# A change to a kernel

A Trainium2 kernel in raw Bass. Each change is traced through the code before it is run; then its result is given, and at the end why.

## The inputs

From the reference program:

~~~python
D_MODEL = 1024
BATCH = 1
SEQ = 512
DEPTH = 2
GRID_W = 64
CTX_LEN = 256
N_MIXERS = 4
N_MOD = 9
EPS = 1e-6
ROPE_BASE = 10000.0
Q_BLOCK = 128
NEG_INF = -1e30
D_FF = 2816
POOL_WINDOWS = (2, 4, 8, 16)
POOL_GROUPS = len(POOL_WINDOWS)
POOL_G = D_MODEL // POOL_GROUPS
DIFF_HEADS = 8
DIFF_DH = D_MODEL // (2 * DIFF_HEADS)
MLA_HEADS = 16
MLA_Q_RANK = 384
MLA_KV_RANK = 256
MLA_NOPE = 64
MLA_ROPE = 32
MLA_V = D_MODEL // MLA_HEADS
NA_HEADS = 16
NA_DH = D_MODEL // NA_HEADS
NA_KH = 8
NA_KW = 16
kernel_name = 'hybrid_interleaved_dit_ctx_prefix'
_drawn_inputs = setup_inputs
def setup_inputs(seed: int = 0) -> dict:
    key = jax.random.key(seed)
    ks = iter(jax.random.split(key, 40))
    D = D_MODEL
    def nrm(shape, s):
        return jax.random.normal(next(ks), shape, jnp.float32) * s
    def gain(shape):
        return 1.0 + nrm(shape, 0.05)
    nA, nB, nC, nD = (n_layers_of(m) for m in range(N_MIXERS))
    return {
        'x': nrm((BATCH, SEQ, D), 1.0),
        'c': nrm((BATCH, D), 1.0),
        'ctx': nrm((BATCH, CTX_LEN, D), 1.0),
        'c_ctx': nrm((D,), 1.0),
        'ada_w': nrm((DEPTH, D, N_MOD * D), 0.5 * D ** -0.5),
        'ada_b': nrm((DEPTH, N_MOD * D), 0.02),
        'norm_g': gain((DEPTH, 3, D)),
        'ffn_w_in': nrm((DEPTH, 2, D, 2 * D_FF), D ** -0.5),
        'ffn_w_out': nrm((DEPTH, 2, D_FF, D), D_FF ** -0.5),
        'pool_w': nrm((nA, POOL_GROUPS, POOL_G, POOL_G), POOL_G ** -0.5),
        'pool_b': nrm((nA, POOL_GROUPS, POOL_G), 0.02),
        'pool_scale': gain((nA, D)),
        'diff_w_qkv': nrm((nB, D, 3 * D), D ** -0.5),
        'diff_qk_g': gain((nB, 2, DIFF_DH)),
        'diff_lambda': nrm((nB, 4, DIFF_DH), 0.1),
        'diff_sub_g': gain((nB, 2 * DIFF_DH)),
        'diff_w_o': nrm((nB, D, D), D ** -0.5),
        'mla_w_dq': nrm((nC, D, MLA_Q_RANK), D ** -0.5),
        'mla_q_g': gain((nC, MLA_Q_RANK)),
        'mla_w_uq': nrm((nC, MLA_Q_RANK, MLA_HEADS * (MLA_NOPE + MLA_ROPE)), MLA_Q_RANK ** -0.5),
        'mla_w_dkv': nrm((nC, D, MLA_KV_RANK + MLA_ROPE), D ** -0.5),
        'mla_kv_g': gain((nC, MLA_KV_RANK)),
        'mla_w_ukv': nrm((nC, MLA_KV_RANK, MLA_HEADS * (MLA_NOPE + MLA_V)), MLA_KV_RANK ** -0.5),
        'mla_qk_g': gain((nC, 2, MLA_NOPE + MLA_ROPE)),
        'mla_w_o': nrm((nC, MLA_HEADS * MLA_V, D), (MLA_HEADS * MLA_V) ** -0.5),
        'na_w_qkv': nrm((nD, D, 3 * D), D ** -0.5),
        'na_qk_g': gain((nD, 2, NA_DH)),
        'na_rpb': nrm((nD, NA_HEADS, 2 * NA_KH - 1, 2 * NA_KW - 1), 0.5),
        'na_w_o': nrm((nD, D, D), D ** -0.5),
    }
def setup_inputs(seed=0):
    import zlib
    import numpy as np
    out = dict(_drawn_inputs(seed))
    spreads = {}
    factors = {'pool_b': 8.0,
     'pool_scale': 3.896,
     'diff_qk_g': 7.379,
     'diff_lambda': 3.151,
     'diff_sub_g': 5.537}
    for name, (base, spread) in spreads.items():
        noise = np.random.default_rng([zlib.crc32(name.encode()), seed]).standard_normal(out[name].shape)
        drawn = base * np.exp(spread * noise) if base else spread * noise
        out[name] = jnp.asarray(drawn.astype(out[name].dtype))
    for name, factor in factors.items():
        out[name] = (out[name] * factor).astype(out[name].dtype)
    return out
~~~

## The kernel

This version passes the check below. Parts that the changes do not touch are left out, as marked.

~~~python
from contextlib import ExitStack
import numpy as np
import concourse.bass as bass
from concourse import mybir
F32 = mybir.dt.float32
F32R = mybir.dt.float32r
BF16 = mybir.dt.bfloat16
ALU = mybir.AluOpType
ACT = mybir.ActivationFunctionType
AX = mybir.AxisListType
P = 128
D = 1024
DC = D // P
NL, NX = 512, 256
NT = NL + NX
GRID_W = 64
D_FF = 2816
FC = D_FF // P
# ... lines 19 to 25 stand in the diff
EPS = 1e-6
WINDOWS = (2, 4, 8, 16)
PAD = max(WINDOWS) // 2
HALO = PAD
BAND = P + 2 * HALO
HEADS = 8
DH = D // (2 * HEADS)
DV = 2 * DH
TT = NT // P
QT = NL // P
SECOND_SKIP = HEADS * NL + 4 * QT * DH + 2 * TT * NL + TT * DV + 4 * NT + 2 * NL + 2 * NT + TT * DV + TT * 3 * DV + NT
# ... lines 37 to 44 stand in the diff
HK = DC // 2
Q = HK * P
PAIR_BLK = FFN_PAIRS[0] + 1 + BLK_PAIRS[1]
PAIR_WO = PAIR_BLK + BLK_PAIRS[2]
PAIR_FFN = (0, FFN_PAIRS[0] + 1, PAIR_BLK, PAIR_WO + OUT_PAIRS)
# ... lines 50 to 53 left out
ADA_CH = 3
ADA_COLS = ADA_CH * P
ADA_N = MODC // ADA_CH
ADA_FIRST = 2 * DC // ADA_CH
GROUPS = DC // 2
# ... lines 59 to 65 stand in the diff
HALF_AT = {1: (0, 0), 2: (0, 1), 4: (1, 0), 5: (1, 1)}
FIRST_AT = {2: 0, 5: 1}
OTHER_AT = {3: 0, 6: 1}
LOAD_AT = {3: 1}
PARTS3 = 3
SUM_LAG = 2
def parts_of(k):
    return [(q, f0, kp, f0 + OUT_PAIRS * q, k not in BLKS and f0 + kp == FC) for q, (f0, kp) in enumerate(FFN_PARTS[k])]
# ... lines 74 to 78 left out
def ada_unit(k, n, layer):
    if layer == 1:
        return n + ADA_FIRST
    return n - ADA_L0 if k == 0 else n + sum(ADA_L1[:k])
def spans(k, before, start, end, lag=1):
# ... lines 84 to 89 left out
def build(nc, x, ctx_in, c, c_ctx, ada_w, ada_b, norm_g, w_in, w_out, pool_w, pool_b, pool_scale,
          w_qkv, qk_g, lam_p, sub_g, w_o, rope, edge, ident_in, out):
    stack = ExitStack()
    with stack:
        def sb(name, shape, dt=F32, on=stack):
            return on.enter_context(nc.sbuf_tensor(name, shape, dt))
        def sem(name):
            return stack.enter_context(nc.semaphore(name))
        xT = sb("xT", [P, DC, NT])
        late = ExitStack()
        ostage = sb("ostage", [P, QT, D], F32, late)
        late.close()
# ... lines 102 to 104 left out
        again = ExitStack()
        w_again = sb("w_again", [P, 2, KMAX * P], F32R, again)
        again.close()
# ... lines 108 to 137 left out
        ovar = sb("ovar", [P, QT])
        orms = sb("orms", [P, QT])
        edge_sb = sb("edge_sb", [P, len(WINDOWS), 4, PAD])
        ffn = ExitStack()
# ... lines 142 to 147 stand in the diff
        b_lo = sb("b_lo", [P, KP, NT], F32R, blk)
        s_part = sb("s_part", [P, 5, HK, HN], F32R, blk)
        s_skip = sb("s_skip", [P, 2 * NT], F32, blk)
        s_last = sb("s_last", [P, HK, HN], F32R, blk)
# ... lines 152 to 156 left out
        blk.close()
        ahead = ExitStack()
# ... lines 159 to 162 left out
        ahead.close()
        head = ExitStack()
# ... lines 165 to 168 left out
        head.close()
        sums = ExitStack()
        sums_skip = sb("sums_skip", [P, 4 * NT], F32, sums)
        s4_f32 = sb("s4_f32", [P, HK, HN], F32, sums)
        sums_gap = sb("sums_gap", [P, 2 * NT], F32, sums)
        sum_f32 = sb("sum_f32", [P, 4, 2, HN], F32, sums)
        sums.close()
        setup = ExitStack()
# ... lines 177 to 181 left out
        setup.close()
        rounded = ExitStack()
        first_view = sb("first_view", [P, GROUPS, DC, 2, 2 * P], F32R, rounded)
        rounded.close()
        tokens_in = ExitStack()
        tokens_skip = sb("tokens_skip", [P, GROUPS // 2, DC, 2, 2 * P], F32, tokens_in)
        xstage = sb("xstage", [P, TT, D], F32, tokens_in)
        tokens_in.close()
        pool = ExitStack()
        usb = sb("usb", [P, 2, TT, 2 * P], F32, pool)
        pool.close()
        attn = ExitStack()
# ... lines 194 to 210 left out
        attn.close()
        second = ExitStack()
        second_skip = sb("second_skip", [P, SECOND_SKIP], F32, second)
        second_raw = sb("second_raw", [P, 2, DC // 2 * P], F32, second)
        second.close()
        rest = ExitStack()
        rest_skip = sb("rest_skip", [P, SECOND_SKIP], F32, rest)
        second_rest = sb("second_rest", [P, 2, DC // 2 * P], F32R, rest)
        rest.close()
        wo_late = ExitStack()
# ... lines 221 to 224 left out
        wo_late.close()
        over = ExitStack()
        stack.enter_context(over)
        a_hold = sb("a_hold", [P, 2 * FP * NT], F32, over)
        bands = ExitStack()
        band_ends = sb("band_ends", [P, 2, len(WINDOWS), P + HALO], F32, bands)
        edge_cols = sb("edge_cols", [P, 2, len(WINDOWS), PAD], F32, bands)
        bands.close()
        sil = sb("sil", [P, NT])
        prod = sb("prod", [P, NT])
        ada = ExitStack()
        ada_raw = sb("ada_raw", [P, 2, DC // 2, ADA_COLS], F32, ada)
        ada_acc = sb("ada_acc", [P, 2, ADA_COLS], F32, ada)
        ada.close()
        sq = sb("sq", [P, 2, NT])
# ... lines 240 to 242 left out
        wins = ExitStack()
        win = sb("win", [P, 1 + len(WINDOWS), HELD], F32, wins)
        wins.close()
        ada_parts = sb("ada_parts", [P, PARTS3, 2 * ADA_COLS], BF16)
        pu = stack.enter_context(nc.psum_tensor("pu", [P, 4, 512], F32))
        pv = stack.enter_context(nc.psum_tensor("pv", [P, 4, 512], F32))
        def ps(ch, s):
            return pu[:, ch, 0:NL] if s == 0 else pu[:, 2 + ch, 0:NX]
# ... lines 251 to 269 left out
        def norm_rope(engine, step, t):
            g = 0 if t < QT else 2
            v = qkv[:, t, g * DH:2 * DV].rearrange("p (g d) -> p g d", d=DH)
            step(engine.tensor_tensor(v, v, rr[:, row_slot(t), g:4].unsqueeze(2).broadcast_to((P, 4 - g, DH)), ALU.mult))
            if t >= QT:
                engine.tensor_tensor(v, v, gqk[:, g:4, :], ALU.mult).then_inc(k_ctx_ready, 1)
                return
            for w in range(2):
                c_ = qk_c[:, w * DV:(w + 1) * DV].rearrange("p (c d) -> p c d", d=DH)
                engine.tensor_tensor(c_, v[:, 2 * w:2 * w + 2, :], rope_g[:, w, t, 0:1, :].broadcast_to((P, 2, DH)), ALU.mult)
# ... lines 280 to 282 left out
                for b in range(2):
                    last = engine.tensor_tensor(o_[:, :, :, b, :], x_[:, :, :, 1 - b, :],
                                                sn[:, :, :, b, :].broadcast_to((P, 2, 2, DH // 4)), ALU.mult)
            step(last)
            engine.tensor_tensor(qkv[:, t, 0:2 * DV], qk_c[:], qk_s[:], ALU.add).then_inc(qk_ready, 1)
        def copy_out(engine, done, run, t):
            j0, j1 = OUT_RUNS[run]
            engine.wait_ge(ot_done, QT * run + t + 1)
            src, dst = pv[:, t, 0:(j1 - j0) * P], ostage[:, t, j0 * P:j1 * P]
            i = engine.activation(dst, src, ACT.Copy) if done is not o_late[0] else engine.tensor_copy(dst, src)
# ... lines 293 to 330 left out
        sq_ready = sem("sq_ready")
# ... lines 332 to 365 left out
        blk_done = sem("blk_done")
# ... lines 367 to 481 left out
        P1, P6, P2, P5, P7, P3, P4 = range(7)
# ... lines 483 to 501 left out
        def _(sp):
# ... lines 503 to 517 left out
            def load_granule(k, n, layer):
                src = ada_w[layer - 1].rearrange("(b k p) (u n) -> p b k u n", p=P, b=2, n=ADA_COLS)
                u = ada_unit(k, n, layer)
                for b in range(2):
                    sp.wait_ge(ada_half[b], ADA_BASE[k] + n + 1)
                    sp.dma_start(ada_raw[:, b], src[:, b, :, u, :]).then_inc(ada_in[b], 16)
# ... lines 524 to 657 left out
        def _(gp):
# ... lines 659 to 665 left out
            nc.gpsimd.tensor_tensor(sel[:], ident[0:4, 0:2], ident[0:4, 2:4], ALU.add).then_inc(cs4_ready, 1)
            def add(i, step, r, x0, x1):
                if adds_before(i) + step:
                    gp.wait_ge(sqa_step, adds_before(i) + step)
                nc.gpsimd.tensor_tensor(sqa[:, r], x0, x1, ALU.add).then_inc(sqa_step, 1)
            def sum_chunks(i, at={}):
                n = NORM_N[i]
                if i in WIDE:
                    for m in range(1, DC - 4):
                        gp.wait_ge(sq_ready, sq_before(i) + m + 1)
                        add(i, m - 1, slice(0, n), (sqa if m > 1 else sq[:, 0, :])[:, 0:n], sq[:, m % 2, 0:n])
                    for s_ in range(2):
                        r = seg(i, s_)
                        for m in range(DC - 4, DC - 1):
                            gp.wait_ge(sq_ready, sq_before(i) + 4 * s_ + m + 1)
                            add(i, 3 * s_ + m - 1, r, sqa[:, r], sq[:, m % 2, r])
                        inv_rms_tokens(i, s_)
                    return
                for m in range(1, DC - 2):
                    gp.wait_ge(sq_ready, sq_before(i) + m + 1)
                    add(i, m - 1, slice(0, n), (sqa if m > 1 else sq[:, 0, :])[:, 0:n], sq[:, m % 2, 0:n])
                    if m in at:
                        at[m]()
                for s_ in range(2):
                    r = seg(i, s_)
                    gp.wait_ge(sq_ready, sq_before(i) + DC - 1 + 2 * s_)
                    add(i, DC - 3 + s_, r, sqa[:, r], sq[:, 0, r])
                    inv_rms_tokens(i, s_)
            def sum_pooled():
                i = POOL_NORM
                for s_ in range(2):
                    r = SEG[s_]
                    for m in range(1, DC - 1):
                        gp.wait_ge(sq_ready, sq_before(i) + DC * s_ + m + 1)
                        add(i, 6 * s_ + m - 1, r, (sqa if m > 1 else sq[:, 0, :])[:, r], sq[:, m % 2, r])
                    inv_rms_tokens(i, s_)
            def build_windows():
# ... lines 703 to 706 left out
                nc.gpsimd.tensor_tensor(mid, mid, ident[:], ALU.add).then_inc(win_ready, 1)
                c0, c1 = 0, HELD
                for g in range(len(WINDOWS)):
# ... lines 710 to 712 left out
                    nc.gpsimd.tensor_tensor(win[:, g + 1, c0:c1], win[:, g, c0 + up:c1 + up],
                                            win[:, g, c0 - down:c1 - down], ALU.add).then_inc(win_ready, 1)
# ... lines 715 to 718 left out
            def granule_rests(k):
                rest = ada_acc[:].rearrange("p s n -> p (s n)")
# ... lines 721 to 737 left out
            for w in range(2):
                gain = gqk[:, 2 * w:2 * w + 1, :].broadcast_to((P, QT, DH))
                nc.gpsimd.tensor_tensor(rope_g[:, w, :, 0, :], rope_sb[:, :, 0, :], gain, ALU.mult).then_inc(rope_ready, 1)
                gain = gqk[:, 2 * w:2 * w + 1, :].rearrange("p t (a b d) -> p t a b d", a=2, b=2)
                for b in range(2):
                    nc.gpsimd.tensor_tensor(halves(rope_g[:, w, :, 1, :])[:, :, :, b, :],
                                            halves(rope_sb[:, :, 1, :])[:, :, :, b, :],
                                            gain[:, :, :, 1 - b, :].broadcast_to((P, QT, 2, DH // 4)),
                                            ALU.mult).then_inc(rope_ready, 1)
            gp.wait_ge(rope_ready, 6)
            def inv_rms(h, t):
# ... lines 749 to 751 left out
                nc.gpsimd.tensor_tensor(ss[:, row_slot(t), g], ss[:, row_slot(t), g], eps4[:, g], ALU.add).then_inc(rr_step, 1)
# ... lines 753 to 786 left out
        def _(act):
            def split_hi(ch, pair, k, after=None):
                act.wait_ge(raw_ready[ch], 16 * (pair + 1))
                act.wait_ge(unit_done[ch], pair + 1 if after is None else after)
                act.activation(w_hi[:, ch, 0:k * P], w_raw[:, ch, 0:k * P], ACT.Copy).then_inc(hi_ready[ch], 1)
            def first_part(k, n):
                c = ADA_BASE[k] + n
                act.wait_ge(ada_step, DC * (c + 1) + 1)
                act.wait_ge(ada_red, c + 1)
                act.activation(ada_parts[:, 0, :], ada_acc[:].rearrange("p s n -> p (s n)"), ACT.Copy).then_inc(part_ready, 1)
            def other_parts(k, n):
                for i in range(1, PARTS3):
                    act.wait_ge(rest_ready, 2 * (ADA_BASE[k] + n) + i)
                    act.activation(ada_parts[:, i, :], ada_acc[:].rearrange("p s n -> p (s n)"), ACT.Copy).then_inc(part_ready, 1)
            def silu_pair(pair, f, n, nxt, k, p, ada, hi_first=False, next_hi=None, to=a_hi):
# ... lines 802 to 804 left out
                if hi_first:
                    split_hi(0, pair + 1, nxt)
# ... lines 807 to 809 left out
                if not hi_first and nxt:
                    if next_hi:
                        next_hi(0)
                    else:
                        split_hi(0, pair + 1, nxt)
                if ada[0]:
                    first_part(k, p - 1)
                if next_hi:
                    next_hi(1)
                elif nxt:
                    split_hi(1, pair + 1, nxt)
# ... lines 821 to 839 left out
            def second_w_hi(i, j):
                if j in (3, 5):
                    split_hi(j // 2 - 1, tail_pair(i) + 2, DC, tail_pair(i) + 2)
            def wide_hi(i, m):
                for ch in range(2):
                    split_hi(ch, wide_pair(i, 0), wide_k(i), wide_pair(i, 0) if i == 5 else None)
# ... lines 846 to 880 left out
            def next_hi(i, ch):
                split_hi(ch, tail_pair(i) + 1, DC)
# ... lines 883 to 885 left out
            def ffn_act(k, nxt):
                n = FFN_N[k]
                for q, f0, kp, p0, last in parts_of(k):
# ... lines 889 to 897 left out
                        with act.Fori(lo, hi) as f:
                            silu_pair(b + f, f, n, DC, k, p + f, ada)
                    silu_pair(b + kp - 1, kp - 1, n, kp, k, p0 + kp - 1, [beside(k, p0 + kp - 1, lag) for lag in (1, SUM_LAG)])
                    squares = last and k < 3
                    def out_pair(m, nxt_, ada):
# ... lines 903 to 913 stand in the diff
                    for lo, hi, ada in spans(k, p0 + kp, 1, OUT_PAIRS - 1, (1, SUM_LAG)):
                        with act.Fori(lo, hi) as m:
                            out_pair(m, kp, ada)
                    if k == 3 and last:
                        for run in range(2):
                            for t in range(QT):
                                copy_out(act, o_early, run, t)
                    if squares:
                        tail_act(FFN_NORM[k])
                    else:
                        out_pair(OUT_PAIRS - 1, nxt if last else DC, [beside(k, p0 + kp + OUT_PAIRS - 1, lag) for lag in (1, SUM_LAG)])
                if k in BLKS:
                    block_act(k)
            def block_w_hi(g, p, free=None):
                if p in raw_of:
                    act.wait_ge(blk_in[raw_of[p]], 16 * (g + 1))
                else:
                    act.wait_ge(blk_t, 4 * g + sum_of[p] + 1)
                if free is None:
                    act.wait_ge(blk_done, 7 * g + p - 6)
                elif p != P3 and p != P4:
                    act.wait_ge(unit_done[0 if p < P5 else 1], free)
                act.activation(w_slot(w_hi, wx_hi, p), w_source[p], ACT.Copy).then_inc(blk_hi, 1)
            def block_ahead_hi(g, pair, ch):
                for p in ((P1, P6, P2), (P5, P7))[ch]:
                    block_w_hi(g, p, pair + 1)
            def block_silu(g, half):
                if half == 0:
                    act.wait_ge(blk_done, 7 * g + P2 + 1)
                    act.activation(sil[:, BLK_HALF[0]], pu[:, 0, 0:HN], ACT.Silu).then_inc(blk_sil, 1)
                else:
                    act.wait_ge(blk_u, 5 * g + C21 + 1)
                    act.activation(sil[:, BLK_HALF[1]], sil[:, BLK_HALF[1]], ACT.Silu).then_inc(blk_sil, 1)
# ... lines 947 to 950 left out
            def block_hold(g, which, bank, p):
                act.wait_ge(blk_done, 7 * g + p + 1)
                act.activation(p_held[:, which, :], bank[:, 0:HN], ACT.Copy).then_inc(blk_held, 1)
            def block_pair_act(g, f, first, nxt, sums=False):
                if not first:
                    block_act_hi(g - 1, f - 1, 0)
                block_w_hi(g, P3, 0 if first else None)
                if not first:
                    block_silu(g - 1, 1)
                block_hold(g, 0, pu[:, 0], P1)
                if sums:
                    act.wait_ge(blk_sum, 16 * sums)
                    act.activation(s_hi[S4], s4_f32[:], ACT.Copy).then_inc(blk_shi, 1)
# ... lines 964 to 986 stand in the diff
                else:
                    act.wait_ge(blk_done, 7 * g + P7 + 1)
                    split_hi(1, *nxt)
            def block_sums_hi(z, jj):
# ... lines 991 to 993 left out
            def block_act(k):
                p0, z = BLK_AT[k], BLKS.index(k)
                b, parts = PAIR_FFN[k] + p0, BLK_PARTS[k]
# ... lines 997 to 1002 left out
                for f0, kp, whole, g0 in parts:
# ... lines 1004 to 1009 left out
                    block_silu(g0 + n - 1, 1)
                    block_act_hi(g0 + n - 1, kp - 1, 1)
                    last = f0 + kp == FC
                    def out_pair(m, ahead=False):
                        for ch in range(2):
                            if ahead:
                                block_ahead_hi(g0 + n, pair + OUT_PAIRS, ch)
                            else:
                                split_hi(ch, pair + m + 1, kp)
# ... lines 1019 to 1157 left out
            def attn_act(h, do_a, do_b, do_c):
# ... lines 1159 to 1172 left out
                if do_a:
# ... lines 1174 to 1176 left out
                    elif h:
                        act.wait_ge(qkv_done, TT * HEADS)
                        for ch in range(2):
                            split_hi(ch, PAIR_WO, DC)
# ... lines 1181 to 1185 left out
                if not do_a:
# ... lines 1187 to 1190 left out
                    act.activation(ob[:], pu[:, 0, :], ACT.Square).then_inc(osq_ready, 1)
                if do_b:
                    act.wait_ge(pv_done, g + 1)
                    act.activation(oT[:, bass.ds(g, 1), :].rearrange("p o q -> p (o q)"), pu[:, 0, :],
# ... lines 1195 to 1275 left out
        def _(pe):
# ... lines 1277 to 1391 left out
            def turn_out(run):
                j0, j1 = OUT_RUNS[run]
                for ch in range(2):
                    pe.wait_ge(psum_used[ch], PAIRS - 1 + run)
                for t in range(QT):
                    if run:
                        pe.wait_ge(o_early, QT * (run - 1) + t + 1)
# ... lines 1399 to 1445 left out
            def block_pe(k):
# ... lines 1447 to 1451 left out
                def product(g, p):
# ... lines 1453 to 1460 left out
                    last.then_inc(blk_done, 1)
                def block_pair(g, pair=None, sums=0):
# ... lines 1463 to 1471 left out
                    if sums:
                        pe.wait_ge(blk_h, 7 * sums - 1)
# ... lines 1474 to 1483 left out
                    if sums:
                        pe.wait_ge(blk_h, 7 * sums)
# ... lines 1486 to 1629 left out
            def score(g, i):
# ... lines 1631 to 1636 left out
                for b in range(2):
                    ks = slice(b * KEYS, (b + 1) * KEYS)
                    for n, (q_, k_) in enumerate(((qT_hi, kT_hi), (qT_hi, kT_lo), (qT_lo, kT_hi))):
                        for c in range(2):
                            d = slice(c * DH, (c + 1) * DH)
                            last = pe.matmul(pu[:, 2 * c + b, 0:KEYS], q_[d, i * P:(i + 1) * P], k_[d, ks],
# ... lines 1643 to 1652 left out
            def values(g):
# ... lines 1654 to 1656 left out
                for k in range(TT):
                    for n, (v_, a_) in enumerate(((vs_hi, aT_hi), (vs_hi, aT_lo), (vs_lo, aT_hi))):
                        last = pe.matmul(pu[:, 0, :], v_[:, k, :], a_[:, k, :], start=(k == 0 and n == 0),
# ... lines 1660 to 1671 left out
            def out_sums(g):
                pe.wait_ge(osq_ready, g + 1)
                pe.wait_ge(exp_done, 2 * QT * (h_of(g) + 1) + 4)
                for t in range(QT):
                    last = pe.matmul(pu[:, 3, t:t + 1], ob[:, t * P:(t + 1) * P], ones[:, 0:1], start=True, stop=True)
# ... lines 1677 to 1679 left out
            def out_spread(g):
                pe.wait_ge(orms_ready, g + 1)
                for t in range(QT):
                    last = pe.matmul(pu[:, 2, t * P:(t + 1) * P], orms[:, t:t + 1].broadcast_to((P, P)), ident[:],
# ... lines 1684 to 1866 left out
        def _(dve):
# ... lines 1868 to 1873 left out
                dve.tensor_tensor(last_slot(i, w_lo, ch, k), last_slot(i, w_raw, ch, k), last_slot(i, w_hi, ch, k).bitcast(F32),
                                  ALU.subtract).then_inc(split_ready[ch], 1)
            def next_lo(ch, pair):
                dve.wait_ge(hi_ready[ch], pair + 1)
                dve.tensor_tensor(next_w_lo[:, ch, :], next_raw[:, ch, :], next_w_hi[:, ch, :].bitcast(F32),
# ... lines 1879 to 1897 stand in the diff
            def block_t(g, i):
                if i == T1:
                    dve.wait_ge(blk_in[0], 16 * (g + 1))
                    dve.wait_ge(blk_in[2], 16 * (g + 1))
                    x0, x1 = raw_quarter(UP, 0), raw_quarter(GATE, 0)
# ... lines 1903 to 1919 left out
            def block_w_lo(g, p):
# ... lines 1921 to 1925 left out
                if p == P1 or p == P3:
                    dve.wait_ge(blk_w, 7 * g + p + 1)
                    dve.sem_inc(blk_free[raw_of[p]], 1)
            def block_ahead_lo(g, ch):
                if ch == 0:
                    block_t(g, T1)
                    block_w_lo(g, P1)
                    block_t(g, T2)
                    block_w_lo(g, P6)
                    block_t(g, T3)
                    block_w_lo(g, P2)
                else:
                    block_w_lo(g, P5)
                    block_w_lo(g, P7)
            def block_u(g, o, p, bank, held, which):
                dve.wait_ge(blk_done, 7 * g + p + 1)
                if which is not None:
                    dve.wait_ge(blk_u, 5 * g + which + 1)
                dve.tensor_tensor(o, bank[:, 0:HN], held, ALU.add).then_inc(blk_u, 1)
            def block_c21(g):
                block_u(g, sil[:, BLK_HALF[1]], P4, pu[:, 3], u_held[:, 0], U2)
                dve.tensor_tensor(prod[:, BLK_HALF[1]], u_held[:, 1], p_held[:, 1], ALU.add).then_inc(blk_u, 1)
            def block_prod(g, half):
# ... lines 1949 to 1951 left out
                dve.tensor_tensor(prod[:, r], prod[:, r], sil[:, r], ALU.mult).then_inc(blk_prod, 1)
# ... lines 1953 to 1962 left out
            def block_pair_dve(g, f, count, first, nxt, sums=False):
# ... lines 1964 to 1968 left out
                if sums:
                    dve.wait_ge(blk_shi, 7 * sums)
                    dve.wait_ge(blk_sum, 16 * sums)
# ... lines 1972 to 1977 left out
                if nxt is None:
                    block_t(g + 1, T1)
                    block_w_lo(g + 1, P1)
                    block_t(g + 1, T2)
                dve.wait_ge(blk_held, 2 * g + 1)
                block_u(g, u_held[:, 0], P6, pu[:, 1], p_held[:, 0], None)
                if nxt is None:
                    block_w_lo(g + 1, P6)
                    block_t(g + 1, T3)
                    block_w_lo(g + 1, P2)
                    block_w_lo(g + 1, P5)
                else:
                    split_lo(0, *nxt)
                block_u(g, u_held[:, 1], P7, pu[:, 3], u_held[:, 0], U2)
                if nxt is None:
                    block_w_lo(g + 1, P7)
                else:
                    split_lo(1, *nxt)
                block_u(g, prod[:, BLK_HALF[0]], P3, pu[:, 2], u_held[:, 0], U2)
                block_prod(g, 0)
            def block_sums(k, jj):
# ... lines 1999 to 2001 left out
                def whole(o, j, half):
                    r = slice(j, j + 2), BLK_HALF[half]
                    link(dve.tensor_tensor(o, h_hi[:, r[0], r[1]].bitcast(F32), h_lo[:, r[0], r[1]].bitcast(F32), ALU.add))
# ... lines 2005 to 2013 left out
                link(dve.tensor_tensor(f[S1], f[S1], f[S3], ALU.add))
# ... lines 2015 to 2024 left out
            def block_dve(k):
                p0, gk, parts = BLK_AT[k], 2 * (k % 2), BLK_PARTS[k]
# ... lines 2027 to 2066 left out
            def mul_pair(k, pair, count, f, n, nxt, granule=None, next_lo=None, to=(a_hi, a_lo)):
                if granule is not None:
                    half_granule(k, granule, 0)
                if next_lo:
                    next_lo(0)
                elif nxt:
                    split_lo(0, pair + 1, nxt)
                if granule is not None:
                    half_granule(k, granule, 1)
# ... lines 2076 to 2078 left out
                for s in range(2 if n == NT else 1):
                    last = dve.tensor_tensor(prod[:, SEG[s]], ps(1, s), sil[:, SEG[s]], ALU.mult)
# ... lines 2081 to 2083 left out
                elif nxt:
                    split_lo(1, pair + 1, nxt)
# ... lines 2086 to 2088 left out
            def add_out(ch, pair, m, gk, n, banks=ps):
                dve.wait_ge(unit_done[ch], pair + 2)
                for s in range(2 if n == NT else 1):
                    last = dve.scalar_tensor_tensor(xT[:, m, SEG[s]], banks(ch, s), gate[:, gk, s, m],
                                                    xT[:, m, SEG[s]], ALU.mult, ALU.add)
                last.then_inc(psum_used[ch], 1)
            def ffn_dve(k, nxt):
                n, gk = FFN_N[k], 2 * (k % 2)
                for q, f0, kp, p0, last in parts_of(k):
                    b = PAIR_FFN[k] + p0
                    a_ = k * FC + f0
                    for lo, hi, ada in spans(k, p0, 0, kp - 1):
                        if k == 3 and q == 0 and lo in HALF_AT:
                            half_granule(3, *HALF_AT[lo])
# ... lines 2103 to 2106 left out
                    if k == 0 and q == 0:
# ... lines 2108 to 2111 left out
                        dve.tensor_tensor(lam_sb[:, 0::2, :], lam_sb[:, 0::2, :], lam_sb[:, 1::2, :], ALU.mult).then_inc(lam_step, 1)
                        dve.wait_ge(lam_step, 1)
                        dve.tensor_reduce(lam_s[:, 0:2], lam_sb[:, 0::2, :], AX.X, ALU.add).then_inc(lam_step, 1)
# ... lines 2115 to 2121 left out
                    if last and k < 3:
                        continue
                    ada = beside(k, p0 + kp + OUT_PAIRS - 1)
                    out_pair(k, p0, kp, b, OUT_PAIRS - 1, [slice(DC - 2 + ch, DC - 1 + ch) for ch in range(2)], gk, n,
                             nxt if last else DC, ada)
# ... lines 2127 to 2136 stand in the diff
            def tail_chunk(i, s_, ch):
                n, pair, r, m = TAILS.index(i), tail_pair(i), seg(i, s_), DC - 2 + ch
                gk, gs = (0, 2, 0, 1)[n], mod_seg(i, s_)
                if s_ == 0:
# ... lines 2141 to 2143 left out
                dve.scalar_tensor_tensor(xT[:, m, r], tail_bank(i, ch, s_), gate[:, gk, gs, m:m + 1], xT[:, m, r], ALU.mult,
                                         ALU.add).then_inc(tail_add if s_ == 0 else psum_used[ch], 1)
            def wide_chunk(i, s_, c):
# ... lines 2147 to 2151 left out
                dve.scalar_tensor_tensor(xT[:, m, r], wide_bank(i, c, s_), gate[:, gk, gs, m:m + 1], xT[:, m, r], ALU.mult,
                                         ALU.add).then_inc(psum_used[c % 2] if s_ else tail_add, 1)
# ... lines 2154 to 2162 left out
            def norm_rms(i, s_):
# ... lines 2164 to 2166 left out
                dve.tensor_scalar(var[:, 0, t0:t1], sum_cols(s_)[:, t0:t1], 1.0 / D, EPS, ALU.mult, ALU.add).then_inc(var_part, 1)
                dve.wait_ge(var_part, n)
                dve.scalar_tensor_tensor(var[:, 1, t0:t1], sum_cols(s_)[:, TT + t0:TT + t1], 1.0 / D, var[:, 0, t0:t1], ALU.mult,
                                         ALU.add).then_inc(var_ready, 1)
            def norm_scale(i, s_, j):
# ... lines 2172 to 2176 left out
                dve.scalar_tensor_tensor(xn[:, j % 2, r], xT[:, j, r], amul[:, k, ms, j:j + 1], pv[:, s_, 0:r.stop - r.start],
                                         ALU.mult, ALU.mult).then_inc(xn_ready[s_], 1)
            def norm_lo(i, s_, j):
                r, ms, sh = seg(i, s_), mod_seg(i, s_), 3 * NORM_K[i] * DC + j
                dve.wait_ge(hhi_ready[s_], DC * i + j + 1)
                dve.scalar_tensor_tensor(h_lo[:, j, r], xn[:, j % 2, r], mod[:, ms, sh:sh + 1], h_hi[:, j, r].bitcast(F32),
                                         ALU.add, ALU.subtract).then_inc(h_ready[s_], 1)
# ... lines 2184 to 2197 left out
            def first_mods(g):
                dve.wait_ge(first_done, g + 1)
                for m in range(2):
                    c0, at = DC * m + 2 * g, first_at(m, 0)
                    last = dve.tensor_tensor(mod[:, :, c0:c0 + 2],
                                             pv[:, 3, at:at + 2 * P].rearrange("p (c n) -> p n c", c=2)[:, 0:2, :],
                                             par[:, 0:1, c0:c0 + 2].broadcast_to((P, 2, 2)), ALU.add)
# ... lines 2205 to 2207 left out
                dve.scalar_tensor_tensor(amul[:, 0, :, 2 * g:2 * g + 2], mod[:, :, DC + 2 * g:DC + 2 * g + 2], 1.0,
                                         par[:, 0:1, c0:c0 + 2].broadcast_to((P, 2, 2)), ALU.add, ALU.mult).then_inc(first_mod, 1)
                dve.wait_ge(first_mod, 2 * g + 2)
            def add_group(g, s_):
                dve.wait_ge(y_done, 4 * s_ + g + 1)
                for o in range(2):
                    m = 2 * g + o
                    dve.wait_ge(bias_ready[s_], m + 1)
                    dve.scalar_tensor_tensor(xT[:, m, SEG[s_]], y_bank(g, o, s_), pscl[:, s_, m:m + 1], xT[:, m, SEG[s_]],
                                             ALU.mult, ALU.add).then_inc(pt_ready, 1)
            def make_bands():
                dve.wait_ge(win_ready, 2 + len(WINDOWS))
                dve.wait_ge(act_ready, FC + 1)
                for e_, at in ((0, 2 * HALO), (1, 2 * HALO + P - PAD)):
                    last = dve.tensor_tensor(edge_cols[:, e_], win[:, 1:, at:at + PAD], edge_sb[:, :, e_, :], ALU.mult)
                mod_link(last)
                for g, w in enumerate(WINDOWS):
                    for e_, c0, p0 in ((0, 2 * HALO, 0), (1, HALO, P)):
                        c1 = c0 + P + HALO
                        dve.scalar_tensor_tensor(band_ends[:, e_, g], win[:, 0, c0:c1], -float(w), win[:, g + 1, c0:c1],
                                                 ALU.mult, ALU.add).then_inc(mod_step, 1)
# ... lines 2229 to 2231 left out
                        dve.scalar_tensor_tensor(band_ends[:, e_, g, p0:p0 + PAD], cols, -float(w), edge_cols[:, e_, g],
                                                 ALU.mult, ALU.add)
                    dve.scalar_tensor_tensor(win[:, g + 1, HALO:HALO + BAND], win[:, 0, HALO:HALO + BAND], -float(w),
                                             win[:, g + 1, HALO:HALO + BAND], ALU.mult, ALU.add).then_inc(band_ready, 1)
# ... lines 2236 to 2256 left out
            def add_bias(L, c0, c1, to=mod):
                for s_ in range(2):
                    last = dve.tensor_tensor(to[:, s_, c0:c1], pv[:, 2, ADA_COL[L] + 2 * c0 + s_:ADA_COL[L] + 2 * c1:2], par[:, L, c0:c1], ALU.add)
# ... lines 2260 to 2262 left out
            def gates(L, ks):
                for s_ in range(2):
                    for k in ks:
                        last = dve.tensor_scalar(gate[:, k, s_, :], mod[:, s_, (3 * k + 2) * DC:(3 * k + 3) * DC],
                                                 1.0 if k == 1 else 0.5, None, ALU.mult)
                return last
            def scales(L, ks):
                for s_ in range(2):
                    for k in ks:
                        last = dve.scalar_tensor_tensor(amul[:, k, s_, :], mod[:, s_, (3 * k + 1) * DC:(3 * k + 2) * DC], 1.0,
                                                        par[:, L, C_NORM_G + k * DC:C_NORM_G + (k + 1) * DC], ALU.add, ALU.mult)
# ... lines 2274 to 2279 left out
            def second_mods():
                for s_ in range(2):
                    last = dve.tensor_copy(mod[:, s_, 0:ADA_CH * ADA_L1[0]], lam_sb[:, s_, 0:ADA_CH * ADA_L1[0]])
                mod_link(last)
                add_bias(1, ADA_CH * ADA_L1[0], MODC - ADA_CH * ADA_L1[3])
                mod_link(scales(1, (0, 1, 2)))
                mod_link(gates(1, (0, 1)))
            def sum_squares(h, t):
# ... lines 2288 to 2292 left out
                dve.tensor_reduce(ss[:, row_slot(t), g:4], qk_sq[:, t % 2, g * DH:2 * DV].rearrange("p (g d) -> p g d", d=DH),
                                  AX.X, ALU.add).then_inc(ss_ready, 1)
            def row_max(step, g, i):
                for c in range(2):
# ... lines 2297 to 2300 left out
                    dve.tensor_scalar(nm[:, i % 2, c:c + 1], mx[:, c:c + 1], -DH ** -0.5, None, ALU.mult).then_inc(nm_ready, 1)
# ... lines 2302 to 2307 left out
            def combine(step, g, i):
# ... lines 2309 to 2311 left out
                step(dve.scalar_tensor_tensor(rz[:, 1:2], zz[:, i, 0:1], rz[:, 0:1], nlam[:], ALU.mult, ALU.mult))
                dve.wait_ge(ta_done, 2 * n + 1)
                dve.scalar_tensor_tensor(a[:], e[:, i % 2, 1, :], rz[:, 1:2], e[:, i % 2, 0, :], ALU.mult,
                                         ALU.add).then_inc(a_ready, 1)
# ... lines 2316 to 2321 left out
            def out_var(g):
                dve.wait_ge(ostat_done, g + 1)
                dve.scalar_tensor_tensor(ovar[:], pu[:, 3, 0:QT], 1.0 / DV, ez[:], ALU.mult, ALU.add).then_inc(ovar_ready, 1)
            def keep_eps(step, g, held):
# ... lines 2326 to 2328 left out
                step(dve.scalar_tensor_tensor(ez[:], z0, EPS, z0, ALU.mult, ALU.mult))
            def out_norm(g):
                dve.wait_ge(ors_done, g + 2)
                o = oT[:, bass.ds(g, 1), :].rearrange("p o q -> p (o q)")
                dve.scalar_tensor_tensor(o, o, subg[:], pu[:, 2, :], ALU.mult, ALU.mult).then_inc(on_ready, 1)
# ... lines 2334 to 2409 left out
            def token_vars(s_):
                t0, t1 = tiles(0, s_)
                dve.wait_ge(x_squares, t1)
                dve.tensor_scalar(var[:, 1, t0:t1], var[:, 0, t0:t1], 1.0 / D, EPS, ALU.mult, ALU.add).then_inc(var_ready, 1)
# ... lines 2414 to 2471 left out
            dve.tensor_scalar(nlam[:], nlam[:], -LAM_INIT, None, ALU.add).then_inc(lam_step, 1)
# ... lines 2473 to 2531 left out
~~~

## The check

Each version is built for the chip and then run in the instruction-level simulator with its race detector on. The run must end, and the outputs must be finite and agree with the reference within bounds. A version can fail by a data race, a semaphore race, a deadlock, NaN or inf, wrong values, a read of memory that it has not written, or a refusal by the build. The simulator fills memory that was never written with NaN and refuses most reads of bytes that still belong to an earlier tile.

## Change 1, to the kernel above

~~~diff
--- before.py
+++ after.py
@@ -19,7 +19,7 @@
 PARTS = 2
 FP = FC // PARTS
 OUT_PAIRS = DC // 2
-FFN_PARTS = {0: ((0, 8), (8, 7), (15, 7)), 1: ((0, 7),), 3: ((0, FP), (FP, FP))}
+FFN_PARTS = {0: ((0, 8), (8, 8), (16, 6)), 1: ((0, 8),), 3: ((0, FP), (FP, FP))}
 FFN_PAIRS = {k: sum(kp + OUT_PAIRS for _, kp in parts) for k, parts in FFN_PARTS.items()}
 N_MOD = 9
 MODC = N_MOD * DC
@@ -37,8 +37,8 @@
 LAM_INIT = 0.8 - 0.6 * float(np.exp(-0.3 * 1))
 BLKS = (1, 2)
 BLK_WHOLE = 3
-BLK_PARTS = {1: ((7, 6, 3, 0), (13, 4, 0, 3), (17, 5, 0, 7)),
-             2: ((0, 6, 3, 12), (6, 6, 0, 15), (12, 5, 0, 21), (17, 5, 0, 26))}
+BLK_PARTS = {1: ((8, 6, 3, 0), (14, 3, 0, 3), (17, 5, 0, 6)),
+             2: ((0, 6, 3, 11), (6, 6, 0, 14), (12, 5, 0, 20), (17, 5, 0, 25))}
 BLK_AT = {1: FFN_PAIRS[1], 2: 0}
 BLK_PAIRS = {k: BLK_AT[k] + BLK_WHOLE + OUT_PAIRS * len(BLK_PARTS[k]) for k in BLKS}
 HN = NT // 2
@@ -59,7 +59,7 @@
 GATE_FIRST = 2 * DC
 GATE_COUNT = FFN_PARTS[0][0][1] - 2
 ADA_L0 = ADA_N - ADA_FIRST
-ADA_L1 = (11, 11, 0, 2)
+ADA_L1 = (10, 12, 0, 2)
 ADA_COUNT = (ADA_L0 + ADA_L1[0],) + ADA_L1[1:]
 ADA_BASE = tuple(sum(ADA_COUNT[:k]) for k in range(4))
 ADA_COL = (0, 2 * P)
@@ -142,6 +142,10 @@
         a_hi = sb("a_hi", [P, FP, NT], F32R, ffn)
         a_lo = sb("a_lo", [P, FP, NT], F32R, ffn)
         ffn.close()
+        running = ExitStack()
+        run_skip = sb("run_skip", [P, (FP + FFN_PARTS[1][0][1]) * NT], F32, running)
+        ada_run = sb("ada_run", [P, 2, ADA_COLS], F32, running)
+        running.close()
         blk = ExitStack()
         KP = BLK_PARTS[2][0][1]
         b_hi = sb("b_hi", [P, KP, NT], F32R, blk)
@@ -903,11 +907,11 @@
                         p = p0 + kp + m
                         if ada[1]:
                             other_parts(k, p - SUM_LAG)
-                        for ch in range(2):
-                            if nxt_:
+                        if nxt_:
+                            for ch in range(2):
                                 split_hi(ch, PAIR_FFN[k] + p + 1, nxt_)
-                            if ada[0] and ch == 0:
-                                first_part(k, p - 1)
+                        if ada[0]:
+                            first_part(k, p - 1)
                         if squares:
                             square_out(FFN_NORM[k], PAIR_FFN[k] + p, m)
                     out_pair(0, kp, [beside(k, p0 + kp, lag) for lag in (1, SUM_LAG)])
@@ -964,23 +968,16 @@
                 block_w_hi(g, P4, 0 if first else None)
                 if not first:
                     block_act_hi(g - 1, f - 1, 1)
-                if sums:
+                if nxt is None:
                     block_w_hi(g + 1, P1)
-                    block_silu(g, 0)
-                    block_hold(g, 1, pu[:, 2], P5)
                     block_w_hi(g + 1, P6)
+                else:
+                    act.wait_ge(blk_done, 7 * g + P6 + 1)
+                    split_hi(0, *nxt)
+                block_silu(g, 0)
+                if nxt is None:
                     block_w_hi(g + 1, P2)
-                else:
-                    if nxt is None:
-                        block_w_hi(g + 1, P1)
-                        block_w_hi(g + 1, P6)
-                    else:
-                        act.wait_ge(blk_done, 7 * g + P6 + 1)
-                        split_hi(0, *nxt)
-                    block_silu(g, 0)
-                    if nxt is None:
-                        block_w_hi(g + 1, P2)
-                    block_hold(g, 1, pu[:, 2], P5)
+                block_hold(g, 1, pu[:, 2], P5)
                 if nxt is None:
                     block_w_hi(g + 1, P5)
                     block_w_hi(g + 1, P7)
@@ -1879,19 +1876,20 @@
                                   ALU.subtract).then_inc(split_ready[ch], 1)
             def half_granule(k, n, b):
                 c = ADA_BASE[k] + n
+                run = ada_acc if k == 3 else ada_run
                 dve.wait_ge(ada_in[b], 16 * (c + 1))
                 for i in range(DC // 2):
                     j = b * DC // 2 + i
-                    if j == 0:
+                    if j == (0 if k == 3 else DC - 1):
                         dve.wait_ge(part_ready, PARTS3 * c + 1)
                     dve.wait_ge(ada_step, DC * c + j + 1)
                     for s_ in range(2):
                         w = cs[:, s_ * DC + j:s_ * DC + j + 1]
                         if j == 0:
-                            last = dve.tensor_scalar(ada_acc[:, s_, :], ada_raw[:, b, i, :], w, None, ALU.mult)
+                            last = dve.tensor_scalar(run[:, s_, :], ada_raw[:, b, i, :], w, None, ALU.mult)
                         else:
-                            last = dve.scalar_tensor_tensor(ada_acc[:, s_, :], ada_raw[:, b, i, :], w, ada_acc[:, s_, :],
-                                                            ALU.mult, ALU.add)
+                            last = dve.scalar_tensor_tensor((ada_acc if j == DC - 1 else run)[:, s_, :], ada_raw[:, b, i, :], w,
+                                                            run[:, s_, :], ALU.mult, ALU.add)
                     last.then_inc(ada_step, 1)
                 dve.wait_ge(ada_step, DC * c + (b + 1) * DC // 2 + 1)
                 dve.sem_inc(ada_half[b], 1)
@@ -2127,10 +2125,9 @@
                 if k in BLKS:
                     block_dve(k)
             def out_pair(k, p0, kp, b, m, chunks, gk, n, nxt, ada):
-                if ada:
-                    half_granule(k, p0 + kp + m - 1, 0)
-                    half_granule(k, p0 + kp + m - 1, 1)
                 for ch in range(2):
+                    if ada:
+                        half_granule(k, p0 + kp + m - 1, ch)
                     add_out(ch, b + kp + m, chunks[ch], gk, n)
                     if nxt:
                         split_lo(ch, b + kp + m + 1, nxt)
~~~

### Trace

1. Hunks in order.
- `FFN_PARTS`: k=0 becomes (0,8),(8,8),(16,6); k=1 becomes (0,8). Touches the `a_hi`/`a_lo` slots and pair numbers.
- `BLK_PARTS`: k=1 becomes (8,6,3,0),(14,3,0,3),(17,5,0,6); the group bases of k=2 drop by one.
- `ADA_L1`: (11,11,0,2) becomes (10,12,0,2). Touches granule counts and bases.
- New views `run_skip` and `ada_run` on the FFN bytes.
- ACT `out_pair`: `first_part` moves behind both `split_hi` calls.
- ACT `block_pair_act`: the separate order under `sums` is removed.
- DVE `half_granule`: partial sums go to `ada_run` for k≠3, only j=7 writes `ada_acc`, and the `part_ready` wait moves to j=7.
- DVE `out_pair`: the two half granules are split over the channels.

2. Part sums. For k=0, 8+8+6=22=FC and `f0` is 0, 8, 16. The pair base `f0 + OUT_PAIRS*q` gives 0, 12, 24. `FFN_PAIRS[0]` is 22+12=34, as before. `FFN_PAIRS[1]` goes from 11 to 12. For k=1 the block starts at f0=8: 8+6=14, 14+3=17, 17+5=22. Every kp is at most 8, and `a_hi` has FP=11 slots.

3. Do the group bases agree? The first part has 6 features, 3 of them whole, hence 3 groups: g0 0, then 3. The 3-feature part ends at 6 and the 5-feature part at 11. k=2 starts at 11: 6-3=3 gives 14, +6 gives 20, +5 gives 25. Each printed g0 matches, so the 7*g and 5*g counts stay continuous. `KP` stays 6.

4. Granules. ADA_N=72/3=24, ADA_FIRST=16//3=5, ADA_L0=19. `ADA_COUNT` is (29,12,0,2) and `ADA_BASE` is (0,29,41,41); before it was (0,30,41,41). Layer 1 still totals 24. `second_mods` copies 30 columns and `add_bias` starts at 30, both from the same constant. Granule n stands beside pair n+1, by `half_granule(k, p0 + kp + m - 1, ...)`. The last granule of k=0, n=28, falls at pair 29, the last feature pair of the third part (24..29); formerly n=29 fell at pair 30. The last granule of k=1, n=11, falls at pair 12, the first whole pair of the block; formerly n=10 at pair 11, the same place. The body of `beside` is left out.

5. Bytes of `ada_run`, in units of NT=768 words from the common base. `a_hi` is 0..11 and `a_lo` 11..22. `run_skip` is 11+8=19 units. `ada_run` is 2*384=768 words, exactly unit 19, which is `a_lo[:, 8]`. Parts of k=0 and k=1 use at most `a_lo[:, 0:8]`, units 11..19. k=3 does use `a_lo[:, 8]`, but there `run = ada_acc`. No space is added, since the view ends inside `a_lo`.

6. Is `ada_run` read before written? At j=0, `tensor_scalar(run[:, s_, :], ...)` writes both rows. j=1..6 read and write the same rows. j=7 reads `run` and writes `ada_acc`. The first read therefore follows j=0, behind `ada_step, DC*c + 2`. For c=0 the waits run 1, 2, ... 8; for c=40 they run 321 ... 328. The next granule's j=0 waits for DC*(c+1)+1, the count of the previous j=7, so overwriting `ada_run` is ordered by completion. The Trainium skill's VectorE page says DRAIN does not make a same-engine read-after-write safe, and these waits are in place.

7. Is the write to `ada_acc` at j=7 ordered against its readers? Readers are `first_part`, `other_parts` and the Pool rests that rewrite it. The third `part_ready` of granule c-1 brings the count to 3c+1 given the base of 1, and j=7 waits for exactly that. The last rest is needed by the last part (`rest_ready, 2*c + i`), so Pool has finished too. For k=3 the wait is at j=0, where `ada_acc` is first written. `first_part` waits for `DC*(c+1)+1`, reached only after j=7. Crossing to c=41 holds, since c=40's parts must be complete.

8. Does unit 19 carry anything else? `first_view` is 16384 words, 21.3 units, so its fourth group covers unit 19. DVE waits `first_done, g + 1` for each group in `first_mods`, before the norm that feeds FFN 0, so those reads have ended. `xstage` ends at unit 18.7. `usb` covers 0..4. `sum_f32` is at 8..12 and `s4_f32` at 4..6. `s_part` starts at 12 and holds 5*4*384=7680 words, 10 units: 12..22. It does cover unit 19.

9. Can granule 11 of k=1 meet `s_part`? The fourth of the five slots of `s_part` is units 18..20, and its upper two chunks are unit 19, the later `jj`. The printed `mul_pair` does both halves of the granule before its product. The first whole pair does that at pair 12. The sums come from DVE's `block_sums`, and ACT's rounding follows them by semaphore. If `block_sums` for the later `jj` follows pair 12 on DVE, its write to unit 19 follows the last `ada_run` read. The deciding lines of `block_dve` and `block_act` are left out, as are the tensors of `ahead` and `head`. This stays open, with no printed line showing an overlap in time.

10. ACT `out_pair` at pair p now runs other_parts(p-2), split ch0 and ch1 of p+1, then first_part(p-1). DVE runs half 0, add ch0, split_lo ch0, half 1, add ch1, split_lo ch1. Is there a cycle? Half 1 waits for all parts of granule p-2, which ACT issues first in the pair. `split_hi(1, p+1)` waits for unit p of channel 1, whose weights were split during pair p-1 and which needs no granule p-1. `first_part` then waits for half 1, and DVE's `split_lo(0)` ahead of it needs only the ch0 rounding. No cycle appears in the printed waits. PE's placement of the reduction is left out, but `ada_red` counts once per granule.

11. Half-granule buffers: `load_granule` waits `ada_half[b]` per half, and each half increments its own semaphore after its last `ada_step`. Doing them further apart does not change either count.

12. `block_pair_act` under `sums`. The old branch rounded weights of g+1 unconditionally, which fits only `nxt is None`. The first part of each block has 3 groups, so a next group exists. New order: P1, P6, silu, P2, hold, P5, P7. With P1, P6, P2, P5 = 0, 1, 2, 3, the weight slots wait for `blk_done` 7g+1, 7g+2, 7g+3, silu for 7g+3, hold for 7g+4: monotone. P6 may also wait for `blk_t` of g+1. DVE issues T1, P1 low and T2 before `blk_held, 2*g + 1`, and that held value is posted by ACT earlier in the pair. T3 comes after U2, which needs P6 done and that same hold, not the second hold. DVE's `blk_shi` wait is met by the S4 rounding, which precedes this code. No cycle closes.

13. Operands: `ada_run` is F32 in SBUF and starts at partition 0 like the other inputs, so the quadrant rule of the VectorE page is kept. Register-valued n inside loops only enters waits, and `k == 3` is a plain Python test.

14. Weighing. Counts, bases and semaphore orders close. The riskiest new access is `ada_run` on unit 19, shared with `s_part` and possibly unseen views. Against FFN data it is closed by `(FP + FFN_PARTS[1][0][1]) * NT`, and against itself by the `ada_step` waits. A race at the start of the k=1 block is the remaining possibility. The forecast is a pass.

Verdict before the run: it passes the check (chance of passing: 72 in 100).

### Result

The version passed the check. It also gave the right result on a Trainium2 chip.

## Why change 1 passed

A near version failed with a data race:

~~~text
RaceCondition: Single-core race (core 0)
WRITE(sq) without proper synchronization with prior op WRITE(ada_raw) that updates ada_in0 to 432, but this WRITE only waited on ada_in0 >= 416. The prior op is SDMA packets on HWDGE queue of SP (qSPDynamicHW) engines 0,1,2,3,4,5,6,7,8,9,10,11,12,13,14,15 (#129 on engine 0).
Prior Instruction I-288 :  SP DMACopy out=[dt.float32@ada_raw_set:[[3072, 128], [384, 4], [1, 384]], R64[SP_bcreg0_lo:SP_bcreg0_hi]] in=[dt.float32@in_ada_w_set:R[SP_tmp_286][[9216, 128], [1179648, 4], [1, 384]], R64[SP_bcreg0_lo:SP_bcreg0_hi]] queue=qSPDynamicHW mode=Copy oob_is_err=True cce_op=AluOpType.bypass single_packet=False ant_dge_precooked=True  update:S[ada_in0]+=16
[cut]
~~~

From that version to this one (the hunks that bear on the fault; 6 others are left out):

~~~diff
--- before.py
+++ after.py
@@ -20,5 +20,5 @@
 FP = FC // PARTS
 OUT_PAIRS = DC // 2
-FFN_PARTS = {0: ((0, FP), (FP, FP)), 1: ((0, 10),), 3: ((0, FP), (FP, FP))}
+FFN_PARTS = {0: ((0, 8), (8, 8), (16, 6)), 1: ((0, 8),), 3: ((0, FP), (FP, FP))}
 FFN_PAIRS = {k: sum(kp + OUT_PAIRS for _, kp in parts) for k, parts in FFN_PARTS.items()}
 N_MOD = 9
@@ -60,5 +60,5 @@
 GATE_COUNT = FFN_PARTS[0][0][1] - 2
 ADA_L0 = ADA_N - ADA_FIRST
-ADA_L1 = (8, 14, 0, 2)
+ADA_L1 = (10, 12, 0, 2)
 ADA_COUNT = (ADA_L0 + ADA_L1[0],) + ADA_L1[1:]
 ADA_BASE = tuple(sum(ADA_COUNT[:k]) for k in range(4))
~~~

The change moves granule counts and pair numbers together. The easiest place to break is the tail of feed-forward 0. `sq` is allocated straight after `ada.close()`, so it lies on the first bytes of `ada_raw`. Its `[P, 2, NT]` is 1536 words, exactly the b=0 half, and `square_out` runs in the output pairs of the last part.

In the near version, `ADA_L1 = (8, 14, 0, 2)` gives 19+8=27 granules beside k=0. Its last part has feature pairs 15 to 25 and output pairs 26 to 29. Granule n stands beside pair n+1, so granule 26 fell at pair 27, one pair after the first squares. Its load raises `ada_in0` to 16*27=432. The `sq` write had behind it only granule 25, at 416, which is the message's pair. The message names no pair number, so placing the write at pair 26 is likely.

Here `(16, 6)` puts the last features at pairs 24 to 29 and the first squares at pair 30. `ADA_L1 = (10, 12, 0, 2)` gives 29 granules, the last at pair 29. DVE's wait `ada_in[b], 16 * (c + 1)` then reaches 464 before any square of those output pairs. The rule, from the message and the skill's architecture page, is that a compute engine's write needs a semaphore path from the earlier SP DMA on those bytes.

The trace in hindsight. The forecast was right. Step 4 came nearest: "the last granule of k=0, n=28, falls at pair 29, the last feature pair". It never linked that to `sq` lying on `ada_raw`, and step 14 names `ada_run` as the riskiest access, so the risk shown by the near run was not closed. Step 2 is false in "Every kp is at most 8": k=3 keeps kp=FP=11, which still fits the 11 slots. The other numbers recount correctly. Step 9 rested on left-out lines of `block_dve`, and step 10 left PE's reduction open. The simulator pass settles both doubts for the checker, and the chip run adds a right result there.

To carry over. When work items are redistributed beside numbered pairs, compare the last item's pair with the first pair that writes a buffer sharing the item's DMA staging bytes, here `sq` on `ada_raw`.
